# A change to a kernel

A Trainium2 kernel in raw Bass. Each change is traced through the code before it is run; then its result is given, and at the end why.

## The inputs

From the reference program:

~~~python
D_MODEL = 1024
BATCH = 1
SEQ = 512
DEPTH = 1
MLA_HEADS = 8
MLA_NOPE = 64
MLA_ROPE = 32
MLA_V = 64
MLA_QK = MLA_NOPE + MLA_ROPE
MLA_Q_RANK = 384
MLA_KV_RANK = 256
ROPE_THETA = 10000.0
NSA_HEADS = 8
NSA_KV_HEADS = 2
NSA_GROUP = NSA_HEADS // NSA_KV_HEADS
NSA_HEAD_DIM = 64
N_BRANCH = 3
CMP_BLOCK = 32
CMP_STRIDE = 16
CMP_HIDDEN = 128
SEL_BLOCK = 64
SEL_TOP_N = 16
WINDOW = 512
FORCE_SCORE = 1e4
REL_BUCKETS = 32
REL_MAX_DIST = 128
D_FF = 4 * D_MODEL
Q_BLOCK = 128
SEL_Q_BLOCK = 64
EPS = 1e-6
MLA_OUT = MLA_HEADS * MLA_V
NSA_OUT = NSA_HEADS * NSA_HEAD_DIM
MIX_WIDTH = MLA_OUT + NSA_OUT
IN_SPLIT_SIZES = (MLA_Q_RANK, MLA_KV_RANK, MLA_ROPE, NSA_HEADS * NSA_HEAD_DIM,
                  2 * N_BRANCH * NSA_KV_HEADS * NSA_HEAD_DIM, N_BRANCH * NSA_HEADS)
D_IN = sum(IN_SPLIT_SIZES)
kernel_name = "hymba_mla_nsa_hybrid_block"
_drawn_inputs = setup_inputs
def setup_inputs(seed: int = 0) -> dict:
    key = jax.random.key(seed)
    ks = jax.random.split(key, 21)
    L = DEPTH
    def nrm(k, shape, scale):
        return jax.random.normal(k, shape, jnp.float32) * scale
    def gain(k, shape):
        return 1.0 + 0.01 * jax.random.normal(k, shape, jnp.float32)
    return {
        "x": nrm(ks[0], (BATCH, SEQ, D_MODEL), 1.0),
        "ln1_g": gain(ks[1], (L, D_MODEL)),
        "w_in": nrm(ks[2], (L, D_MODEL, D_IN), D_MODEL ** -0.5),
        "mla_cq_norm_g": gain(ks[3], (L, MLA_Q_RANK)),
        "mla_ckv_norm_g": gain(ks[4], (L, MLA_KV_RANK)),
        "mla_w_uq": nrm(ks[5], (L, MLA_Q_RANK, MLA_HEADS * MLA_QK), MLA_Q_RANK ** -0.5),
        "mla_w_ukv": nrm(ks[6], (L, MLA_KV_RANK, MLA_HEADS * (MLA_NOPE + MLA_V)), MLA_KV_RANK ** -0.5),
        "mla_q_gain": gain(ks[7], (L, MLA_QK)),
        "mla_k_gain": gain(ks[8], (L, MLA_QK)),
        "nsa_q_gain": gain(ks[9], (L, NSA_HEAD_DIM)),
        "nsa_k_gain": gain(ks[10], (L, N_BRANCH, NSA_HEAD_DIM)),
        "nsa_cmp_pe": nrm(ks[11], (L, 2, CMP_BLOCK, NSA_HEAD_DIM), 0.1),
        "nsa_cmp_w1": nrm(ks[12], (L, 2, CMP_BLOCK * NSA_HEAD_DIM, CMP_HIDDEN), (CMP_BLOCK * NSA_HEAD_DIM) ** -0.5),
        "nsa_cmp_w2": nrm(ks[13], (L, 2, CMP_HIDDEN, NSA_HEAD_DIM), CMP_HIDDEN ** -0.5),
        "rel_bias": nrm(ks[14], (REL_BUCKETS, NSA_HEADS), 0.5),
        "grp_norm_mla": gain(ks[15], (L, MLA_OUT)),
        "grp_norm_nsa": gain(ks[16], (L, NSA_OUT)),
        "w_o": nrm(ks[17], (L, MIX_WIDTH, D_MODEL), MIX_WIDTH ** -0.5),
        "ln2_g": gain(ks[18], (L, D_MODEL)),
        "w_up": nrm(ks[19], (L, D_MODEL, D_FF), D_MODEL ** -0.5),
        "w_down": nrm(ks[20], (L, D_FF, D_MODEL), D_FF ** -0.5),
    }
def setup_inputs(seed=0):
    import zlib
    import numpy as np
    out = dict(_drawn_inputs(seed))
    spreads = {}
    factors = {'ln1_g': 4.749,
     'mla_cq_norm_g': 8.0,
     'mla_ckv_norm_g': 7.623,
     'mla_q_gain': 8.0,
     'mla_k_gain': 8.0,
     'nsa_q_gain': 8.0,
     'nsa_k_gain': 8.0,
     'grp_norm_mla': 8.0,
     'grp_norm_nsa': 8.0,
     'ln2_g': 7.643}
    for name, (base, spread) in spreads.items():
        noise = np.random.default_rng([zlib.crc32(name.encode()), seed]).standard_normal(out[name].shape)
        drawn = base * np.exp(spread * noise) if base else spread * noise
        out[name] = __import__('jax').numpy.asarray(drawn.astype(out[name].dtype))
    for name, factor in factors.items():
        out[name] = (out[name] * factor).astype(out[name].dtype)
    return out
~~~

## The kernel

This version passes the check below. Parts that the changes do not touch are left out, as marked.

~~~python
from contextlib import ExitStack
import concourse.bass as bass
import numpy as np
from concourse import mybir
F32 = mybir.dt.float32
F32R = mybir.dt.float32r
ALU = mybir.AluOpType
ACT = mybir.ActivationFunctionType
AX = mybir.AxisListType
P = 128
D_MODEL, SEQ, D_FF = 1024, 512, 4096
NT = SEQ // P
KD = D_MODEL // P
HEADS = 8
NOPE, ROPE, QK, VD = 64, 32, 96, 64
Q_RANK, KV_RANK = 384, 256
HD = 64
CMP_BLOCK, CMP_STRIDE, CMP_HIDDEN = 32, 16, 128
N_CMP = SEQ // CMP_STRIDE - 1
# ... lines 20 to 55 left out
PIECES = weight_pieces()
# ... lines 57 to 64 left out
class Signal:
# ... lines 66 to 68 left out
    def mark(self, key=0):
        self.count += self.step
        self.known[self.name, key] = self.count
        return self.sem, self.step
    def at(self, key=0):
        return self.sem, self.known.get((self.name, key), self.step)
UNITS = [("mla", t, h) for t in range(NT) for h in range(HEADS)]
# ... lines 76 to 82 stand in the diff
HEADS_AT = {1: QK_ROWS[-2], 5: QK_ROWS[-1]}
# ... lines 84 to 94 stand in the diff
ROWS = [(b, t) for b in ("nkv", "cmp") for t in range(NT)]
def unit_of(row, piece_):
    return 2 + (4 * row + piece_) * 27 // 32
ROW_END = [unit_of(r, 3) for r in range(len(ROWS))]
NORM_AT = {ROW_END[0]: ("nkv", 0), ROW_END[1]: ("nkv", 1), 9: ("nq", 3), ROW_END[2]: ("nkv", 2), ROW_END[3]: ("nkv", 3),
           16: ("nq", 2), 19: ("nq", 1), 22: ("nq", 0)}
NORMS = list(NORM_AT.values())
NQ_BLOCKS = {0: [(0, 0), (0, 1)], 1: [(0, 2), (0, 3)], 2: [(1, 0)], 3: [(1, 1), (1, 2), (1, 3)]}
for _t in range(NT):
# ... lines 104 to 114 left out
def last_user(piece):
    what, i, _, _ = PIECES[piece]
# ... lines 117 to 129 left out
for _m, _n in enumerate(SPLITS[RING:]):
# ... lines 131 to 140 left out
    else:
        SPLIT_AFTER.setdefault(_g, []).append(_n)
MIX_AT = {9: 0, 15: 1, 20: 2, 23: 3}
KC_AT, VC_AT, KT_AT = 19, 27, 25
TAIL = 3 * P
# ... lines 146 to 151 stand in the diff
    if _name == "rel":
        CONST_LOADED = _at
    CONST_AT[_name] = (_at, _n)
    _at += _n
CONST_COLS = _at
def build(nc, a, out, known):
    with ExitStack() as ctx:
        base = (nc.sbuf_base + 63) // 64 * 64
        top = [base]
        def place(name, cols, dt=F32, at=None, parts=P):
            off = top[0] if at is None else at
            if at is None:
                top[0] += cols * 4
            assert off + cols * 4 <= nc.sbuf_usable_end, (name, off)
            return nc.alloc_sbuf_tensor_at(name, [parts, cols], dt, offset=off)[:, :]
        def psum(name):
            return ctx.enter_context(nc.psum_tensor(name, [P, 512], F32))[:, :]
        def signal(name, step=1):
            return Signal(nc, ctx, name, known, step)
# ... lines 171 to 183 left out
        n_v = place("n_v", NT * 2 * P).rearrange("p (t b n) -> p t b n", t=NT, b=2)
        r_bias = top[0]
        bias = place("bias", HEADS * SEQ).rearrange("p (h s) -> p h s", h=HEADS)
        r_bias_c = top[0]
        bias_c = place("bias_c", NT * 2 * P).rearrange("p (t g n) -> p t g n", t=NT, g=2)
# ... lines 189 to 195 stand in the diff
        square = place("square", 512)
        r_onsa = top[0]
        o_nsa = place("o_nsa", 2 * 512).rearrange("p (b n) -> p b n", b=2)
        r_mask = top[0] + 4 * CONST_AT["mask"][0]
# ... lines 200 to 205 left out
        o_mla = place("o_mla", NT * 512, at=r_mla).rearrange("p (t n) -> p t n", t=NT)
# ... lines 207 to 225 left out
        v_diag = place("v_diag", 2 * 256, at=r_mk + 12288).rearrange("p (g n) -> p g n", g=2)
# ... lines 227 to 229 left out
        kc_row = place("kc_row", HD, at=r_mk + 15872, parts=64)
        kc_sq = place("kc_sq", HD, at=r_mk + 16128, parts=64)
        r_mv = r_mk + 16384
        gain_ln2 = place("gain_ln2", D_MODEL, at=r_nk)
        q_pairs = [place(f"q_pairs{i}", HEADS * P, F32R, at=r).rearrange("p (h s) -> p h s", h=HEADS)
# ... lines 235 to 241 stand in the diff
        sq_b = place("sq_b", 2 * 512, at=r_work + 4096).rearrange("p (b n) -> p b n", b=2)
        def const(name, parts=P):
            at, n = CONST_AT[name]
# ... lines 245 to 249 left out
        ident = const("ident")
# ... lines 251 to 266 left out
        D, T, S, O = banks[0:2], banks[2:4], banks[4:6], banks[6:8]
        TD = T + D
# ... lines 269 to 277 left out
        piece_used, taps_used = signal("piece_used"), signal("taps_used")
        dense_done, turned = signal("dense_done"), signal("turned")
        scores, mixed = signal("scores"), signal("mixed")
        pair_hi, pair_lo = signal("pair_hi"), signal("pair_lo")
        squares, copied, turn_hi = signal("squares"), signal("copied"), signal("turn_hi")
# ... lines 283 to 288 stand in the diff
        y_done = signal("y_done")
        rsqrt_done, pool_step, roped = signal("rsqrt_done"), signal("pool_step"), signal("roped")
        o_summed, mix_done = signal("o_summed"), signal("mix_done")
        vec_dram = nc.dram_tensor("bias_by_distance", [HEADS, VEC], F32, kind="Internal").ap()
        def bank_of(kind, key):
            return known.get(("bank", kind, key), 0)
        def raw_free(n):
            what, i, _, split = PIECES[n]
# ... lines 297 to 299 left out
        def used_by(n):
            what, i, _, _ = PIECES[n]
            last = {"uq": Q_RANK // P, "ukv": KV_RANK // P, "wo": 2}.get(what, 4)
            if what[0] == "up":
                return dense_done.at((*what, i))
            if what[0] == "down":
                return mixed.at((*what, NT - 1)) if i == UP_HALF // 2 - 1 else piece_used.at(n)
            if i % last < last - 1:
                return piece_used.at(n)
# ... lines 309 to 314 stand in the diff
            return (D + T) if (half + c) % 2 == 0 else (S + O)
        def backwards(tiles):
            return tiles[:, :, ::-1]
        block = ctx.enter_context(nc.Block())
        @block.sync
        def _(sp):
            def load_x(t):
                sp.dma_start(x[:, t, :], a["x"][t * P:(t + 1) * P, :]).then_inc(*x_in[t].mark())
            sp.dma_start(gain_row, a["gain_ln1"]).then_inc(*gain1_in.mark())
            for n, (what, i, width, split) in enumerate(PIECES):
                if n < NT:
                    load_x(n)
                if n >= RAW:
                    sp.wait_ge(*raw_free(n - RAW))
# ... lines 329 to 334 stand in the diff
                    sp.dma_start(gain_c, a["gain_c"]).then_inc(*gainc_in.mark())
                if n == 4:
                    sp.dma_start(consts[:, P:CONST_LOADED], a["consts"][:, P:]).then_inc(*consts_in.mark())
            for t in range(NT):
                for c in range(2):
                    sp.wait_ge(*y_done.at((t, c)))
                    sp.dma_start(out[t * P:(t + 1) * P, c * 512:(c + 1) * 512],
                                 x[:, t, c * 512:(c + 1) * 512]).then_inc(*y_out.mark((t, c)))
            sp.wait_ge(*y_out.at((NT - 1, 1)))
        @block.gpsimd
        def _(pool):
# ... lines 346 to 349 left out
            def rsqrt(key, out_, in_, width, after=None):
                pool.tensor_scalar(in_, in_, 1.0 / width, EPS, ALU.mult, ALU.add).then_inc(*pool_step.mark(("ms", key)))
# ... lines 352 to 360 left out
            pool.tensor_scalar(const("g_q"), const("g_q"), -float(QK) ** -0.5, 1.0, ALU.mult, ALU.mult).then_inc(*pool_step.mark("gq"))
            pool.tensor_scalar(const("g_nq"), const("g_nq"), -float(HD) ** -0.5, 1.0, ALU.mult, ALU.mult).then_inc(*pool_step.mark("gnq"))
# ... lines 363 to 385 left out
            def rotate(name, t):
                tab = tab_q if name == "uq" else tab_k
                row = qk_row[:, t % 2, :].rearrange("p (h n) -> p h n", h=HEADS)
                fin = qk_out.rearrange("p (h n) -> p h n", h=HEADS)
                tmp = rope_t.rearrange("p (h n) -> p h n", h=HEADS)
# ... lines 391 to 466 left out
        def _(act):
# ... lines 468 to 553 left out
            for i, (name, t) in enumerate(QK_ROWS):
                n, w = (QK, QK) if name == "uq" else (NOPE, NOPE + VD)
                row = qk_row[:, t % 2, :].rearrange("p (h n) -> p h n", h=HEADS)
# ... lines 557 to 568 left out
                for c in range(2):
                    if i >= 2:
                        act.wait_ge(*roped.at(QK_ROWS[i - 2]))
                    if name == "ukv":
                        act.activation(m_v[:, t, 4 * c * VD:(4 * c + 4) * VD].rearrange("p (h n) -> p h n", h=4),
                                       src[c][:, :, NOPE:], ACT.Copy).then_inc(*copied.mark(("v", t, c)))
                    act.activation(row[:, 4 * c:4 * c + 4, 0:n], src[c][:, :, 0:n], ACT.Copy).then_inc(*copied.mark((name, t, c)))
# ... lines 576 to 585 left out
            def exp_unit(n):
                kind, t, h = UNITS[n]
                nk = 2 * P if kind == "cmp" else (t + 1) * P
# ... lines 589 to 591 left out
                if kind == "cmp":
                    act.activation(p_buf[:, n % 2, 0:nk], s_buf[:, n % 2, 0:nk], ACT.Exp, scale=-1.0).then_inc(*probs.mark(n))
                else:
                    m, d = (h + 8 * out_of(n)) % 16, h + 8 * (out_of(n) % 4)
                    act.activation(p_buf[:, n % 2, 0:nk], s_buf[:, n % 2, 0:nk], ACT.Exp, scale=-1.0,
                                   bias=neg_max[:, m:m + 1], accum_out=den[:, d:d + 1]).then_inc(*probs.mark(n))
            def pt_out(n):
# ... lines 599 to 607 stand in the diff
                act.wait_ge(*scaled.at(("nkv", NT - 2 + t // 2)))
                act.activation(raw_cmp[:, t, :], bank[:, 0:256], ACT.Copy).then_inc(*copied.mark(("raw", t)))
                act.activation(gates[:, t, :], bank[:, 256:280], ACT.Exp, scale=-1.0).then_inc(*copied.mark(("cmp", t)))
            def norm_in(key):
# ... lines 612 to 624 left out
                act.activation(n_v[:, t, :, :], src[:, :, 1, :], ACT.Copy).then_inc(*copied.mark(("nv", t)))
                act.activation(two_b(raw_row[:, t % 2, :]), src[:, :, 0, :], ACT.Copy).then_inc(*copied.mark(key))
            def pair_his(n):
                if n in PAIR_KEYS:
                    t = PAIR_KEYS[n]
                    cols = slice(t * P, (t + 1) * P)
                    act.wait_ge(*dense_done.at(("cmp", t)))
# ... lines 632 to 636 left out
                if n in PAIR_QUERIES:
                    t = PAIR_QUERIES[n]
                    dst = q_pairs[t % 2]
                    if n >= N_MLA:
                        act.wait_ge(*(mixed.at(N_MLA - 1) if t == 2 else scores.at(UNITS.index(("win", t + 2, HEADS - 1)))))
                    act.wait_ge(*dve_step.at(("turned", ("nq", t))))
                    act.activation(dst[0:64, 0:4, :], n_q[0:64, :, t * P:(t + 1) * P], ACT.Copy)
                    act.activation(dst[0:64, 4:8, :], n_q[64:128, :, t * P:(t + 1) * P], ACT.Copy)
                    act.activation(dst[64:128, 4:8, :], n_q[64:128, :, t * P:(t + 1) * P], ACT.Copy).then_inc(*pair_hi.mark(("q", t)))
            def mla_step(n):
# ... lines 647 to 649 left out
                if n - 1 in NORM_AT:
                    norm_in(NORM_AT[n - 1])
                if n - 1 in ROW_END[NT:]:
# ... lines 653 to 658 stand in the diff
                for i in range(2):
                    act.activation(tap_planes[0:HD, 2 * i:2 * i + 2, t * P:(t + 1) * P], bank[HD * i:HD * i + HD, :, :],
                                   ACT.Copy).then_inc(*copied.mark(("taps", t, i)))
            def mix_square(g, t):
                src = o_mla[:, t, :] if g == 0 else o_nsa[:, t % 2, :]
# ... lines 664 to 675 left out
            last = len(UNITS)
            for n in range(last + 6):
                if n - 3 >= 0 and n - 3 < last and (n - 3) % 2 == 0:
# ... lines 679 to 684 stand in the diff
                    mla_step(n)
                if u in (1, 3, 5, 7):
                    top_taps(u // 2)
                if u in (6, 8, 10, 12):
                    act.wait_ge(*o_used.at(("mla", u // 2 - 3)))
                    mix_square(0, u // 2 - 3)
                if u in (15, 19):
                    kv = (u - 15) // 4
                    act.wait_ge(*dve_step.at(("z", kv)))
                    act.activation(z_buf[:, 1, kv, :], z_buf[:, 0, kv, :], ACT.Exp, scale=-1.0).then_inc(*exp_small.mark(kv))
# ... lines 695 to 706 stand in the diff
                for m in SPLIT_AT_UNIT.get(n, ()):
                    split_hi(m)
                for t in (3, 2):
                    if u == LN2_AT[t][0]:
# ... lines 711 to 713 left out
            act.wait_ge(*o_used.at(("cmp", 0)))
# ... lines 715 to 722 left out
            for half in range(2):
                for f in range(UP_HALF):
# ... lines 725 to 731 left out
                    act.activation(a_hi[:, f, :], sq_b[:, f % 2, :], ACT.Copy).then_inc(*a_hi_done.mark((half, f)))
# ... lines 733 to 736 left out
        def _(dve):
# ... lines 738 to 786 left out
                dve.tensor_copy(bias_vec[:, lo:hi], TD[bank_of("T", ("vec", j))][32 * j:32 * j + 8, 0:hi - lo]).then_inc(*dve_step.mark(f"vec{j}"))
# ... lines 788 to 831 left out
            def head_rows(name, t):
                n, tab = (QK, tab_q) if name == "uq" else (NOPE, tab_k)
                rs = rs_row[:, 8 * (t % 2):8 * (t % 2) + 8]
                row = qk_row[:, t % 2, :].rearrange("p (h n) -> p h n", h=HEADS)
# ... lines 836 to 850 left out
                dve.tensor_tensor(fin, row, tab[:, t, 0:QK].unsqueeze(1).to_broadcast([P, HEADS, QK]),
                                  ALU.mult).then_inc(*dve_step.mark(("gain", name, t)))
# ... lines 853 to 865 left out
            def low_unit(n):
                kind, t, h = UNITS[n]
                b, nk = n % 2, (t + 1) * P
# ... lines 869 to 872 left out
                if kind == "cmp":
# ... lines 874 to 883 left out
                    dve.tensor_tensor(s3, s3, nm.unsqueeze(2).to_broadcast([P, HEADS, NC]), ALU.subtract).then_inc(*lows.mark(n))
                    return
                m = (h + 8 * out_of(n)) % 16
                other = const("mask")[:, SEQ - nk:] if kind == "mla" else bias[:, h, SEQ - nk:]
                dve.tensor_tensor_reduce(s_buf[:, b, 0:nk], bank[:, 0:nk], other, 1.0, LEAST, ALU.add, ALU.min,
                                         neg_max[:, m:m + 1]).then_inc(*lows.mark(n))
            def pt_out(n):
# ... lines 891 to 902 stand in the diff
                if kind == "cmp":
                    dve.wait_ge(*dve_step.at(("den", t)))
                dve.tensor_scalar(d, d, 1e-30, None, ALU.max).then_inc(*dve_step.mark(("d1", kind, t)))
                dve.wait_ge(*dve_step.at(("d1", kind, t)))
                dve.reciprocal(r, d).then_inc(*dve_step.mark(("d2", kind, t)))
                dve.wait_ge(*dve_step.at(("d2", kind, t)))
                if kind != "mla":
                    j = ("cmp", "sel", "win").index(kind)
# ... lines 911 to 923 stand in the diff
                    if i >= 2 and PARTS[i - 2][1]:
# ... lines 925 to 931 stand in the diff
                        dve.tensor_tensor(o_nsa[:, t % 2, :], o_nsa[:, t % 2, :], tmp, ALU.add).then_inc(*o_used.mark((kind, t)))
            def nsa_sum(key):
                j = NORMS.index(key) % 2
                n = 8 if key[0] == "nq" else 4
# ... lines 936 to 938 left out
            def nsa_row(key):
# ... lines 940 to 944 left out
                row = (nq_row if b == "nq" else raw_row[:, t % 2, 0:n * HD]).rearrange("p (h n) -> p h n", h=n)
                dve.wait_ge(*rsqrt_done.at(key))
                if b == "nq":
                    heads = lambda r: r.rearrange("p r (u n) -> p r u n", u=2)
                    dve.tensor_tensor(heads(nq_row.rearrange("p (r n) -> p r n", r=4)), heads(n_q[:, :, t * P:(t + 1) * P]),
                                      rs.rearrange("p (r u) -> p r u", r=4).unsqueeze(3).to_broadcast([P, 4, 2, HD]), ALU.mult).then_inc(*dve_step.mark(("nr", key)))
                else:
                    dve.wait_ge(*copied.at(key))
                    dve.tensor_tensor(row, row, rs.unsqueeze(2).to_broadcast([P, n, HD]), ALU.mult).then_inc(*dve_step.mark(("nr", key)))
# ... lines 954 to 961 left out
                if b == "nq":
                    gain = const("g_nq").unsqueeze(1).unsqueeze(1).to_broadcast([P, 2, 4, HD])
                    dve.tensor_tensor(fin.rearrange("p (r g n) -> p g r n", r=4, g=2), row.rearrange("p (g r) n -> p g r n", g=2),
                                      gain, ALU.mult).then_inc(*scaled.mark(key))
                else:
                    gain = const("g_nk")[:, HD:3 * HD].rearrange("p (b n) -> p b n", b=2).unsqueeze(2).to_broadcast([P, 2, 2, HD])
                    dve.tensor_tensor(fin[:, 0:256].rearrange("p (b g n) -> p b g n", b=2, g=2), row.rearrange("p (b g) n -> p b g n", b=2),
                                      gain, ALU.mult).then_inc(*scaled.mark(key))
            def nsa_turned(key):
# ... lines 971 to 975 left out
                dve.tensor_copy(dst, backwards(src) if b == "nq" else src).then_inc(*dve_step.mark(("turned", key)))
            def gate_row(t):
                dve.wait_ge(*copied.at(("cmp", t)))
# ... lines 979 to 1000 left out
                                      ALU.subtract).then_inc(*pair_lo.mark(("q", t)))
            dve.wait_ge(*pool_step.at("gnq"))
# ... lines 1003 to 1010 stand in the diff
                    nsa_row(NORM_AT[n - 3])
                if n - 1 in NORM_AT:
                    nsa_sum(NORM_AT[n - 1])
                if n - 1 in ROW_END[NT:]:
                    gate_row(ROW_END.index(n - 1) - NT)
                for m in UNIT_SPLITS.get(n, ()):
                    split_lo(SPLITS[m])
            def low_taps(t):
                bank = TD[bank_of("T", ("taps", t))][:, 0:2 * P].rearrange("p (j s) -> p j s", j=2)
                lo = int(t == 0)
                for i in range(2):
                    dve.wait_ge(*copied.at(("taps", t, i)))
                    dve.tensor_copy(tap_planes[HD:P, 2 * i:2 * i + 2, t * P - 1 + lo:(t + 1) * P - 1],
                                    bank[HD * i:HD * i + HD, :, lo:]).then_inc(*dve_step.mark(("taps", t, i)))
# ... lines 1025 to 1027 left out
            def compress(u):
                if u == KC_AT:
                    dve.wait_ge(*turned.at("kc"))
                    dve.tensor_copy(kc_row, S[1][0:64, TAIL:TAIL + HD]).then_inc(*dve_step.mark("kc0"))
                    dve.wait_ge(*dve_step.at("kc0"))
                    dve.tensor_tensor(kc_sq, kc_row, kc_row, ALU.mult).then_inc(*dve_step.mark("kc1"))
                    dve.wait_ge(*dve_step.at("kc1"))
                    dve.tensor_reduce(kc_ss[0:64, :], kc_sq, AX.X, ALU.add).then_inc(*dve_step.mark("kc_ss"))
                if u == VC_AT:
                    dve.wait_ge(*turned.at("vc"))
                    for h in range(4):
                        ps = slice(32 * h, 32 * h + 32)
                        dve.tensor_copy(v_diag[ps, :, HD * h:HD * h + HD],
                                        S[1][0:NC, TAIL:TAIL + 2 * HD].rearrange("p (g n) -> p g n", g=2)).then_inc(*dve_step.mark(("vd", h)))
                if u == KT_AT - 1:
                    dve.wait_ge(*rsqrt_done.at("kc"))
                    dve.scalar_tensor_tensor(kc_sq, kc_row, kc_rs[0:64, :], const("g_nk", 64)[:, 0:HD], ALU.mult, ALU.mult).then_inc(*dve_step.mark("kc2"))
# ... lines 1045 to 1056 left out
                    dve.tensor_copy(gates, TD[bank_of("T", "gates")][:, 0:NT * 24].rearrange("p (t n) -> p t n", t=NT)).then_inc(*dve_step.mark("gates"))
# ... lines 1058 to 1060 left out
                    dve.tensor_copy(bias_c[:, :, g, :], TD[bank_of("T", ("bc", g))].rearrange("p (t n) -> p t n", t=NT)).then_inc(*dve_step.mark(("bc", g)))
# ... lines 1062 to 1064 left out
                if u in (14, 18):
# ... lines 1066 to 1070 left out
                    dve.tensor_scalar(z_buf[:, 0, kv, :], bank[:, 0:2 * N_CMP], pe_col[:, kv:kv + 1], None, ALU.add).then_inc(*dve_step.mark(("z", kv)))
                if u in (16, 21):
# ... lines 1073 to 1077 left out
                    dve.reciprocal(z_buf[:, 2, kv, :], e).then_inc(*dve_step.mark(("e2", kv)))
# ... lines 1079 to 1081 left out
                    if kv == 0:
                        dve.wait_ge(*pool_step.at("zeros"))
                        dve.tensor_tensor(hid_k.rearrange("p (g c) -> p g c", g=2)[:, :, 0:N_CMP], z, r, ALU.mult).then_inc(*dve_step.mark("hid_k"))
                    else:
                        dve.tensor_tensor(hid_v[:, :, 0:N_CMP], z, r, ALU.mult).then_inc(*dve_step.mark("hid_v"))
                if u - 2 in MIX_AT:
                    mix_lows(0, MIX_AT[u - 2])
            def residual(g, t, c):
# ... lines 1090 to 1095 left out
                dve.tensor_tensor(xs, D[bank_of("D", ("wo", g, t, c))], xs, ALU.add).then_inc(*x2_done.mark((g, t, c)))
            last = len(UNITS)
            for n in range(last + 9):
# ... lines 1099 to 1107 left out
                if n < last:
                    low_unit(n)
                compress(n - N_MLA)
# ... lines 1111 to 1130 stand in the diff
                        dve.wait_ge(*gain2_in.at())
                        ln2_rows(t)
                    if n - N_MLA == LN2_AT[t][2]:
# ... lines 1134 to 1136 left out
            dve.tensor_scalar(mix_row[:, 1, :], o_nsa[:, 0, :], rs_mix[:, NT:NT + 1], None, ALU.mult).then_inc(*mixed_last.mark())
# ... lines 1138 to 1146 left out
            for half in range(2):
                for f in range(UP_HALF):
# ... lines 1149 to 1151 left out
                    dve.tensor_tensor(sq_b[:, f % 2, :], relu_b[:, f % 2, :], relu_b[:, f % 2, :], ALU.mult).then_inc(*sq_done.mark((half, f)))
# ... lines 1153 to 1155 left out
                for c in range(2):
                    for i in range(UP_HALF // 2):
                        after(("down", half, c, i))
                    for t in range(NT):
                        dve.wait_ge(*mixed.at(("down", half, c, t)))
# ... lines 1161 to 1163 left out
                        done = y_done.mark((t, c)) if half else x2_done.mark(("part", c, t))
                        dve.tensor_tensor(xs, down_banks(half, c)[t], xs, ALU.add).then_inc(*done)
        @block.tensor
        def _(pe):
# ... lines 1168 to 1189 left out
            def turn(key, tiles, freed_by, kind="T", step=P):
# ... lines 1191 to 1318 left out
            def compress_tail(u):
                if u == KC_AT:
                    pe.wait_ge(*dve_step.at("hid_k"))
                    pe.matmul(S[1][0:64, TAIL:TAIL + HD], hid_k, const("w2")[:, 0:HD], start=True, stop=True).then_inc(*turned.mark("kc"))
# ... lines 1323 to 1327 left out
                if u == KT_AT:
                    pe.wait_ge(*dve_step.at("kc2"))
                    pe.transpose(S[1][0:64, TAIL:TAIL + 64], kc_sq, ident[0:64, 0:64]).then_inc(*turned.mark("kcT"))
            def score_unit(n):
                kind, t, h = UNITS[n]
                nk = (t + 1) * P
                bank = S[n % 2]
                if n >= 2:
                    pe.wait_ge(*(dve_step.at(("c0", UNITS[n - 2][1])) if UNITS[n - 2][0] == "cmp" else lows.at(n - 2)))
                if n - 2 - N_MLA in TAIL_READ:
                    pe.wait_ge(*dve_step.at(TAIL_READ[n - 2 - N_MLA]))
                compress_tail(n - N_MLA)
                if n < 2:
                    pe.wait_ge(*copied.at(("nq", n)))
                if kind == "mla":
                    if h % 4 == 0:
                        pe.wait_ge(*copied.at(("turned", ("ukv", t, h // 4))))
# ... lines 1345 to 1349 left out
                else:
# ... lines 1351 to 1354 left out
                    pe.matmul(bank[:, 0:nk], q_pairs[t % 2][:, h, :], act_hi[:, at, 0:nk], start=True, stop=False)
                    ins = pe.matmul(bank[:, 0:nk], q_pairs[t % 2][:, h, :], act_lo[:, at, 0:nk], start=False, stop=True)
                ins.then_inc(*scores.mark(n))
            def turn_unit(n):
                kind, t, h = UNITS[n]
# ... lines 1360 to 1384 stand in the diff
                turn(key, [o_nsa[:, NORMS.index(key) % 2, k * P:(k + 1) * P] for k in range(4 if b == "nq" else 2)], (dve_step, ("turned", key)))
            def turn_taps(t):
                turn(("taps", t), [raw_cmp[:, t, j * P:(j + 1) * P] for j in range(2)], (dve_step, ("taps", t, 1)), kind="D")
# ... lines 1388 to 1403 left out
            def turn_mix(g, t):
                pe.wait_ge(*(mixed_last.at() if (g, t) == (1, 0) else mix_done.at((g, t))))
                turn(("mix", g, t), [mix_row[:, MIXES.index((g, t)) % 2, k * P:(k + 1) * P] for k in range(4)],
                     (turn_lo, ("mix", g, t)), kind="D")
            def compress(u):
                if u == 0:
                    pe.wait_ge(*copied.at(("cmp", NT - 1)))
# ... lines 1411 to 1453 left out
            last = len(UNITS)
            for n in range(last + 10):
# ... lines 1456 to 1461 left out
                if n < N_MLA:
                    for r, key in enumerate(ROWS):
                        here = [i for i in range(4) if unit_of(r, i) == n]
                        if here:
                            project(*key, here)
                if n in TURN_AT:
# ... lines 1468 to 1480 stand in the diff
                    if n - N_MLA == LN2_AT[t][2]:
                        turn_ln("ln2", t, kind="D")
                if n == last + 6:
                    pe.wait_ge(*turn_lo.at(("ln2", 2, 1)))
                    up(0, 0, slice(2 * P, SEQ))
# ... lines 1486 to 1497 left out
            for half in range(2):
                for f in range(0 if half else STARTED, UP_HALF):
# ... lines 1500 to 1503 left out
                    up(half, f, slice(0, SEQ)).then_inc(*dense_done.mark(("up", half, f)))
# ... lines 1505 to 1543 left out
    return np.eye(P, dtype=np.float32), mask, rope.reshape(P, -1), onehot
def kernel(**inputs):
# ... lines 1546 to 1552 left out
    for n, (what, i, width, _) in enumerate(PIECES):
# ... lines 1554 to 1556 left out
        elif what in ("uq", "ukv"):
# ... lines 1558 to 1570 left out
    ident, mask, rope, onehot = shape_constants()
# ... lines 1572 to 1584 left out
    for _ in range(2):
        nc = bacc.Bacc("TRN2", target_bir_lowering=False, num_devices=1)
        ins = {k: nc.dram_tensor(k, x.shape, mybir.dt.from_np(x.dtype), kind="ExternalInput").ap() for k, x in arrays.items()}
# ... lines 1588 to 1591 left out
~~~

## The check

Each version is built for the chip and then run in the instruction-level simulator with its race detector on. The run must end, and the outputs must be finite and agree with the reference within bounds. A version can fail by a data race, a semaphore race, a deadlock, NaN or inf, wrong values, a read of memory that it has not written, or a refusal by the build. The simulator fills memory that was never written with NaN and refuses most reads of bytes that still belong to an earlier tile. The race detector takes semaphore waits and drains, with what follows from them, as order. Queue order serves between TensorE's matmuls and transposes, except in the row-tile case below; on another engine it does not order a compute instruction's write after an earlier compute instruction's read, whatever the distance. It also counts as data races, when nothing orders them, two engines on one PSUM bank and 32-partition quadrant, reads included; two matmuls from different row tiles of one tiling mode into one bank and quadrant; and two Pool instructions in which different Q7 cores both read or both write the same 16 partitions, the cores being counted from each operand's start partition. A wait on an engine's compute instruction covers its earlier compute instructions. Most reads of SBUF or PSUM bytes last written under another tensor's name are refused, padding included.

## Change 1, to the kernel above

~~~diff
--- before.py
+++ after.py
@@ -76,7 +76,7 @@
 N_MLA = len(UNITS)
 for _b, _t in (("sel", 3), ("win", 3), ("sel", 2), ("win", 2), ("cmp", 3), ("sel", 1), ("cmp", 2), ("win", 1), ("cmp", 1),
                ("sel", 0), ("win", 0), ("cmp", 0)):
-    UNITS += [(_b, _t, h) for h in range(1 if _b == "cmp" else HEADS)]
+    UNITS += [(_b, _t, h) for h in ([0] if _b == "cmp" else range(HEADS) if (_b, _t) == ("win", 0) else (0, 4, 1, 5, 2, 6, 3, 7))]
 OUTS = list(dict.fromkeys(u[0:2] for u in UNITS))
 QK_ROWS = [(b, t) for b in ("uq", "ukv") for t in range(NT)]
 TURN_AT = {4: QK_ROWS[-2], 8: QK_ROWS[-1]}
@@ -84,11 +84,11 @@
 PARTS = [o for o in OUTS if o[0] in ("win", "cmp")]
 MIXES = [(0, t) for t in range(NT)] + [(1, t) for t in reversed(range(NT))]
 WO_JOBS = [(g, t, c) for g, t in ((0, 0), (0, 1), (0, 2), (0, 3), (1, 3), (1, 2), (1, 1), (1, 0)) for c in range(2)]
-WO_UNITS = [28, 28, 29, 29, 31, 31, 32, 32, 32, 33, 33, 34, 36, 37, 38, 41, 46, 47, 49, 52, 54, 56, 56, 57, 64, 68, 70, 72]
+WO_UNITS = [28, 28, 29, 29, 31, 31, 32, 32, 32, 33, 33, 34, 36, 37, 38, 41, 46, 47, 49, 52, 55, 56, 56, 57, 66, 68, 70, 72]
 WO_AT = {}
 for _n, _u in enumerate(WO_UNITS):
     WO_AT.setdefault(_u, []).append((*WO_JOBS[_n // 2], _n % 2))
-LN2_AT = {3: (56, 60, 62), 2: (62, 68, 69)}
+LN2_AT = {3: (56, 60, 64), 2: (62, 68, 69)}
 STARTED = 3
 WO_LAST = {0: NT - 1, 1: 0}
 WO_SPLIT = {0: 17 - N_MLA, 1: 27 - N_MLA, 2: 30 - N_MLA, 3: 20, 4: 29, 5: 38, 6: 40, 7: 42}
@@ -146,6 +146,21 @@
 TAIL_READ = {KC_AT: "kc0", VC_AT: ("vd", 3), KT_AT: "k_cmp"}
 def out_of(n):
     return OUTS.index(UNITS[n][0:2])
+def paired(m):
+    return OUTS[m][0] != "cmp" and OUTS[m] != ("win", 0)
+FIRST_OF = [min(n for n in range(len(UNITS)) if out_of(n) == m) for m in range(len(OUTS))]
+LAST_OF = [max(n for n in range(len(UNITS)) if out_of(n) == m) for m in range(len(OUTS))]
+LAST_PAIRED = {LAST_OF[m]: m for m in range(len(OUTS)) if paired(m)}
+OUT_BANK, _bank = [], 1
+for _m, (_kind, _) in enumerate(OUTS):
+    OUT_BANK.append(1 - _bank)
+    if _kind != "cmp":
+        _bank = 1 - _bank
+BANK_BEFORE = [max((k for k in range(m) if OUT_BANK[k] == OUT_BANK[m]), default=None) for m in range(len(OUTS))]
+def second_of_pair(n):
+    return (n - FIRST_OF[out_of(n)]) % 2 == 1
+def product_unit(n):
+    return n if not paired(out_of(n)) or second_of_pair(n) else n + 1
 CONST_AT, _at = {}, 0
 for _name, _n in (("ident", P), ("mask", SEQ), ("rope", NT * 64), ("g_q", QK), ("g_k", QK), ("g_nq", HD), ("g_nk", 3 * HD),
                   ("pe", 2 * CMP_BLOCK // 2), ("w2", 2 * HD), ("g_grp", D_MODEL // P), ("rel", HEADS)):
@@ -189,7 +204,11 @@
         r_work = top[0]
         s_buf = place("s_buf", 2 * 512).rearrange("p (b n) -> p b n", b=2)
         p_buf = place("p_buf", 2 * 512).rearrange("p (b n) -> p b n", b=2)
-        pt_buf = place("pt_buf", 2 * 512).rearrange("p (b n) -> p b n", b=2)
+        pt_all = place("pt_buf", 2 * 512)
+        pt_buf = pt_all.rearrange("p (b n) -> p b n", b=2)
+        pt_half = pt_all.rearrange("p (b n) -> p b n", b=4)
+        pt_far = place("pt_far", 2 * 512, at=base).rearrange("p (b n) -> p b n", b=2)
+        o_t_far = place("o_t_far", 512, at=base + 4096)
         raw_all = place("raw_row", 2 * 512)
         raw_row = raw_all.rearrange("p (b n) -> p b n", b=2)
         raw_cmp = raw_all.rearrange("p (t n) -> p t n", t=NT)
@@ -235,7 +254,9 @@
                    for i, r in enumerate((r_mv + 4096, r_mla + 8192))]
         mix_row = place("mix_row", 2 * 512, at=r_mla + 12288).rearrange("p (b n) -> p b n", b=2)
         gate_t = place("gate_t", SEQ, at=r_bias_c, parts=24)
-        z_buf = place("z_buf", 3 * 2 * 2 * N_CMP, at=r_mask).rearrange("p (a b n) -> p a b n", a=3, b=2)
+        z_buf = place("z_buf", 3 * 2 * 2 * N_CMP, at=r_mask + SEQ * 4).rearrange("p (a b n) -> p a b n", a=3, b=2)
+        o_t = place("o_t", 512, at=r_mask)
+        pt_mv = place("pt_mv", 2 * 512, at=r_mv).rearrange("p (b n) -> p b n", b=2)
         a_hi = place("a_hi", UP_HALF * SEQ, F32R, at=r_mla).rearrange("p (f s) -> p f s", f=UP_HALF)
         a_lo = place("a_lo", UP_HALF * SEQ, F32R, at=r_mla + UP_HALF * SEQ * 4).rearrange("p (f s) -> p f s", f=UP_HALF)
         relu_b = place("relu_b", 2 * 512, at=r_work).rearrange("p (b n) -> p b n", b=2)
@@ -283,6 +304,7 @@
         probs, relu_done, a_hi_done = signal("probs"), signal("relu_done"), signal("a_hi_done")
         act_pt, exp_small = signal("act_pt"), signal("exp_small")
         summed, scaled, turn_lo = signal("summed"), signal("scaled"), signal("turn_lo")
+        ot_copied = signal("ot_copied")
         lows, dve_pt, o_used = signal("lows"), signal("dve_pt"), signal("o_used")
         mixed_last = signal("mixed_last")
         dve_step, x2_done, sq_done, a_lo_done = signal("dve_step"), signal("x2_done"), signal("sq_done"), signal("a_lo_done")
@@ -309,6 +331,19 @@
             return dense_done.at(last_user(n))
         def up_bank(half, f):
             return ((S + O) if half == 0 else (D + T))[f % 4]
+        def pt_of(n):
+            i = n % 4
+            if n < 2 * HEADS:
+                return pt_half[:, i, :]
+            if i >= 2:
+                return pt_buf[:, i - 2, :]
+            return pt_far[:, i, :] if n < N_MLA + 4 else pt_mv[:, i, :]
+        def pt_last(n):
+            if n < 4 or n in (2 * HEADS, 2 * HEADS + 1):
+                return None
+            return {2 * HEADS + 2: 2 * HEADS - 1, 2 * HEADS + 3: 2 * HEADS - 1, N_MLA + 4: N_MLA - 1, N_MLA + 5: N_MLA - 1}.get(n, n - 4)
+        def o_t_of(m):
+            return o_t_far if m < NT - 1 else o_t
         def latent_bank(t):
             return (S + O)[t]
         def down_banks(half, c):
@@ -329,6 +364,7 @@
                 sp.dma_start(raw[:, n % RAW, 0:width], a["weights"][n, :, 0:width]).then_inc(*raw_in[n % RAW].mark(n))
                 if n == X_AGAIN:
                     sp.wait_ge(*scaled.at(("nq", 0)))
+                    sp.wait_ge(*mixed.at(N_MLA + 1))
                     for t in range(NT):
                         sp.dma_start(x[:, t, :], a["x"][t * P:(t + 1) * P, :]).then_inc(*x_back.mark(t))
                 if n == 3:
@@ -599,9 +635,9 @@
                 kind, t, h = UNITS[n]
                 nk = 2 * P if kind == "cmp" else (t + 1) * P
                 act.wait_ge(*turned.at(("p", n)))
-                if n >= 2:
-                    act.wait_ge(*mixed.at(n - 2))
-                act.activation(pt_buf[:, n % 2, 0:nk], TD[bank_of("T", ("p", n))][:, 0:nk], ACT.Copy).then_inc(*act_pt.mark(n))
+                if pt_last(n) is not None:
+                    act.wait_ge(*mixed.at(product_unit(pt_last(n))))
+                act.activation(pt_of(n)[:, 0:nk], TD[bank_of("T", ("p", n))][:, 0:nk], ACT.Copy).then_inc(*act_pt.mark(n))
             def compress_in(t):
                 act.wait_ge(*dense_done.at(("cmp", t)))
                 bank = D[bank_of("D", ("cmp", t))]
@@ -653,6 +689,9 @@
                     compress_in(ROW_END.index(n - 1) - NT)
                 for m in UNIT_SPLITS.get(n, ()):
                     split_hi(SPLITS[m])
+            def ot_out(m):
+                act.wait_ge(*mixed.at(LAST_OF[m]))
+                act.activation(o_t_of(m), O[OUT_BANK[m]], ACT.Copy).then_inc(*ot_copied.mark(m))
             def top_taps(t):
                 act.wait_ge(*turned.at(("taps", t)))
                 bank = TD[bank_of("T", ("taps", t))][:, 0:2 * P].rearrange("p (j s) -> p j s", j=2)
@@ -679,6 +718,8 @@
                     pt_out(n - 3)
                 if n - 1 >= 0 and n - 1 < last:
                     exp_unit(n - 1)
+                if n - 5 in LAST_PAIRED:
+                    ot_out(LAST_PAIRED[n - 5])
                 u = n - N_MLA
                 pair_his(n)
                 if n < N_MLA:
@@ -695,12 +736,12 @@
                 if u - 1 in MIX_AT:
                     t = MIX_AT[u - 1]
                     to_hi(("mix", 0, t), act_hi[:, 0:4, t * P:(t + 1) * P], 4, P)
-                done = n - 5
+                done = n - 8
                 if done >= N_MLA and (done < last) and UNITS[done][0] == "cmp" and UNITS[done][1] > 0:
                     t = UNITS[done][1]
                     act.wait_ge(*o_summed.at(("cmp", t)))
                     mix_square(1, t)
-                done = n - 10
+                done = n - 12
                 if done >= N_MLA and UNITS[done][0] == "cmp" and UNITS[done][1]:
                     t = UNITS[done][1]
                     to_hi(("mix", 1, t), act_hi[:, 4:8, t * P:(t + 1) * P], 4, P)
@@ -891,12 +932,13 @@
                 kind, t, h = UNITS[n]
                 nk = 2 * P if kind == "cmp" else (t + 1) * P
                 dve.wait_ge(*turned.at(("p", n)))
-                if n >= 2:
-                    dve.wait_ge(*mixed.at(n - 2))
-                dve.tensor_copy(pt_buf[:, n % 2, 0:nk], TD[bank_of("T", ("p", n))][:, 0:nk]).then_inc(*dve_pt.mark(n))
+                if pt_last(n) is not None:
+                    dve.wait_ge(*mixed.at(product_unit(pt_last(n))))
+                dve.tensor_copy(pt_of(n)[:, 0:nk], TD[bank_of("T", ("p", n))][:, 0:nk]).then_inc(*dve_pt.mark(n))
             def out_row(kind, t):
                 m = OUTS.index((kind, t))
-                bank = O[m % 2].rearrange("p (h n) -> p h n", h=HEADS)
+                bank = O[OUT_BANK[m]].rearrange("p (h n) -> p h n", h=HEADS)
+                heads = lambda row: row.rearrange("p (h n) -> p h n", h=HEADS)
                 d, r = den[:, 8 * (m % 4):8 * (m % 4) + 8], rden[:, 8 * (m % 4):8 * (m % 4) + 8]
                 n = max(i for i, u in enumerate(UNITS) if u[0] == kind and u[1] == t)
                 dve.wait_ge(*probs.at(n))
@@ -911,13 +953,17 @@
                     dve.tensor_tensor(r, r, gates[:, t, 8 * j:8 * j + 8], ALU.mult).then_inc(*dve_step.mark(("d3", kind, t)))
                     dve.wait_ge(*dve_step.at(("d3", kind, t)))
                 rb = r.unsqueeze(2).to_broadcast([P, HEADS, HD])
-                dve.wait_ge(*mixed.at(n))
+                if paired(m) and kind != "mla":
+                    bank = O[OUT_BANK[m]].rearrange("p (r g n) -> p g r n", r=4, g=2)
+                    heads = lambda row: row.rearrange("p (g r n) -> p g r n", g=2, r=4)
+                    rb = r.rearrange("p (g r) -> p g r", g=2).unsqueeze(3).to_broadcast([P, 2, 4, HD])
+                dve.wait_ge(*(turned.at(("orow", kind, t)) if paired(m) else mixed.at(n)))
                 if kind == "mla":
-                    dve.tensor_tensor(o_mla[:, t, :].rearrange("p (h n) -> p h n", h=HEADS), bank, rb, ALU.mult).then_inc(*o_used.mark((kind, t)))
+                    dve.tensor_tensor(heads(o_mla[:, t, :]), bank, rb, ALU.mult).then_inc(*o_used.mark((kind, t)))
                 elif kind == "sel":
                     if t < 2:
                         dve.wait_ge(*mix_done.at((1, t + 2)))
-                    dve.tensor_tensor(o_nsa[:, t % 2, :].rearrange("p (h n) -> p h n", h=HEADS), bank, rb, ALU.mult).then_inc(*o_used.mark((kind, t)))
+                    dve.tensor_tensor(heads(o_nsa[:, t % 2, :]), bank, rb, ALU.mult).then_inc(*o_used.mark((kind, t)))
                 else:
                     i = PARTS.index((kind, t))
                     tmp = raw_row[:, i % 2, :]
@@ -925,7 +971,7 @@
                         dve.wait_ge(*o_summed.at(PARTS[i - 2]))
                     elif i >= 2:
                         dve.wait_ge(*o_used.at(PARTS[i - 2]))
-                    dve.tensor_tensor(tmp.rearrange("p (h n) -> p h n", h=HEADS), bank, rb, ALU.mult).then_inc(*dve_step.mark(("o", kind, t)))
+                    dve.tensor_tensor(heads(tmp), bank, rb, ALU.mult).then_inc(*dve_step.mark(("o", kind, t)))
                     if t == 0:
                         dve.wait_ge(*dve_step.at(("o", kind, t)))
                         dve.wait_ge(*o_used.at(("sel" if kind == "win" else "win", t)))
@@ -1003,8 +1049,6 @@
             def mla_step(n):
                 if n in HEADS_AT:
                     head_rows(*HEADS_AT[n])
-                if n % 8 == 5 and n >= 8:
-                    out_row("mla", n // 8 - 1)
                 if n - 5 in NORM_AT:
                     nsa_turned(NORM_AT[n - 5])
                 if n - 3 in NORM_AT:
@@ -1111,20 +1155,16 @@
                 pair_los(n)
                 if n < N_MLA:
                     mla_step(n)
-                if n == N_MLA + 5:
-                    out_row("mla", NT - 1)
-                done = n - 5
-                if done >= N_MLA and done < last:
-                    kind, t, h = UNITS[done]
-                    if kind == "cmp" or h == HEADS - 1:
-                        out_row(kind, t)
+                for m, at in enumerate(LAST_OF):
+                    if n == at + (7 if paired(m) else 5):
+                        out_row(*OUTS[m])
                 for m in SPLIT_AT_UNIT.get(n - 1, ()):
                     split_lo(m)
                 for g, t, c, j in WO_AT.get(n - N_MLA, ()):
                     if j:
                         residual(g, t, c)
-                done = n - 11
-                if done >= N_MLA and done < last and UNITS[done][0] == "cmp":
+                done = n - 13
+                if done >= N_MLA and done < last and UNITS[done][0] == "cmp" and UNITS[done][1]:
                     mix_lows(1, UNITS[done][1])
                 for t in (3, 2):
                     if n - N_MLA == LN2_AT[t][1]:
@@ -1360,25 +1400,47 @@
                 pe.wait_ge(*probs.at(n))
                 count = 2 if kind == "cmp" else t + 1
                 turn(("p", n), [p_buf[:, n % 2, j * P:(j + 1) * P] for j in range(count)], (act_pt if n % 2 == 0 else dve_pt, n))
+            def out_bank_free(m):
+                if m < 2:
+                    pe.wait_ge(*copied.at(("nq", 2 + m)))
+                    return
+                k2, t2 = OUTS[BANK_BEFORE[m]]
+                pe.wait_ge(*(o_used.at((k2, t2)) if k2 in ("mla", "sel") else dve_step.at(("o", k2, t2))))
             def mix_unit(n):
                 kind, t, h = UNITS[n]
                 m = out_of(n)
-                bank = O[m % 2]
+                bank = O[OUT_BANK[m]]
                 pe.wait_ge(*(act_pt if n % 2 == 0 else dve_pt).at(n))
-                if m < 2 and h == 0:
-                    pe.wait_ge(*copied.at(("nq", 2 + m)))
-                if m >= 2 and (h == 0 or kind == "cmp"):
-                    k2, t2 = OUTS[m - 2]
-                    pe.wait_ge(*(o_used.at((k2, t2)) if k2 in ("mla", "sel") else dve_step.at(("o", k2, t2))))
+                if n == FIRST_OF[m]:
+                    out_bank_free(m)
                 if kind == "cmp":
                     for g in range(2):
-                        ins = pe.matmul(bank[:, 256 * g:256 * g + 256], pt_buf[:, n % 2, g * P:(g + 1) * P], v_diag[:, g, :], start=True, stop=True)
+                        ins = pe.matmul(bank[:, 256 * g:256 * g + 256], pt_of(n)[:, g * P:(g + 1) * P], v_diag[:, g, :], start=True, stop=True)
                 else:
                     for j in range(t + 1):
+                        v = n_v[:, j, int(kind == "win"), HD * (h // 4):HD * (h // 4) + HD]
+                        ins = pe.matmul(bank[:, 64 * h:64 * h + 64], pt_of(n)[:, j * P:(j + 1) * P], v, start=j == 0, stop=j == t)
+                ins.then_inc(*mixed.mark(n))
+            def mix_pair(n):
+                kind, t, _ = UNITS[n]
+                m = out_of(n)
+                at = P * ((n - FIRST_OF[m]) // 2)
+                pe.wait_ge(*(act_pt if n % 2 == 0 else dve_pt).at(n))
+                pe.wait_ge(*(dve_pt if n % 2 == 0 else act_pt).at(n + 1))
+                if n == FIRST_OF[m]:
+                    out_bank_free(m)
+                for j in range(t + 1):
+                    for i in range(2):
+                        h = UNITS[n + i][2]
                         v = m_v[:, j, h * VD:(h + 1) * VD] if kind == "mla" else \
                             n_v[:, j, int(kind == "win"), HD * (h // 4):HD * (h // 4) + HD]
-                        ins = pe.matmul(bank[:, 64 * h:64 * h + 64], pt_buf[:, n % 2, j * P:(j + 1) * P], v, start=j == 0, stop=j == t)
-                ins.then_inc(*mixed.mark(n))
+                        ins = pe.matmul(O[OUT_BANK[m]][64 * i:64 * i + 64, at:at + P], v, pt_of(n + i)[:, j * P:(j + 1) * P], start=j == 0, stop=j == t)
+                ins.then_inc(*mixed.mark(n + 1))
+            def turn_out(m):
+                pe.wait_ge(*ot_copied.at(m))
+                for c in range(4):
+                    ins = pe.transpose(O[OUT_BANK[m]][:, c * P:(c + 1) * P], o_t_of(m)[:, c * P:(c + 1) * P], ident)
+                ins.then_inc(*turned.mark(("orow", *OUTS[m])))
             def turn_nsa(key):
                 b, t = key
                 pe.wait_ge(*scaled.at(key))
@@ -1468,13 +1530,19 @@
                     turn_heads(*TURN_AT[n])
                 compress(n - N_MLA)
                 if n - 4 >= 0 and n - 4 < last:
-                    mix_unit(n - 4)
+                    if not paired(out_of(n - 4)):
+                        mix_unit(n - 4)
+                    elif second_of_pair(n - 4):
+                        mix_pair(n - 5)
                 if n - 2 >= 0 and n - 2 < last:
                     turn_unit(n - 2)
+                if n - 6 in LAST_PAIRED:
+                    turn_out(LAST_PAIRED[n - 6])
                 if n - 4 in NORM_AT:
                     turn_nsa(NORM_AT[n - 4])
-                if n - 9 >= N_MLA and n - 9 < last and UNITS[n - 9][0] == "cmp":
-                    turn_mix(1, UNITS[n - 9][1])
+                for t in range(NT):
+                    if n == UNITS.index(("cmp", t, 0)) + (11 if t else 9):
+                        turn_mix(1, t)
                 for job in WO_AT.get(n - N_MLA, ()):
                     project_out(*job)
                 for t in (3, 2):
~~~

### Trace

1. Hunks in order.
- UNITS: paired NSA heads in order 0,4,1,5,2,6,3,7, except `("win", 0)` and cmp.
- `WO_UNITS` 54→55 and 64→66; `LN2_AT[3]` 62→64.
- New tables `paired`, `FIRST_OF`, `LAST_OF`, `OUT_BANK`, `BANK_BEFORE`, `product_unit`.
- Buffers `pt_half`, `pt_far`, `o_t_far` (at `base`), `o_t` (`r_mask`), `pt_mv` (`r_mv`); `z_buf` moves up 2048 bytes.
- Signal `ot_copied`; `pt_of`, `pt_last`, `o_t_of`; SP also waits `mixed.at(N_MLA + 1)`.
- ACT and DVE `pt_out`, new `ot_out`, later mix steps, `out_row` with permuted views.
- PE `mix_pair`, `turn_out`, `out_bank_free`, later `turn_mix`.

2. Numbering: mla 0..31, sel3 32..39, win3 40..47, sel2 48..55, win2 56..63, cmp3 64, sel1 65..72, cmp2 73, win1 74..81, cmp1 82, sel0 83..90, win0 91..98, cmp0 99. `last` = 100. Outs m = 0..15.

3. Does the pair product compute the right thing? Stationary `v` is [128 keys, 64] and moving `pt` is [128 keys, 128 queries], so the output is [64, 128] at partitions `64 * i`. Column tiles 0 and 64 are legal starts, and N=128 fits the bank. The interleaved groups i=0 and i=1 both use `start=j == 0`. The Trainium skill's PSUM page says `first_mm` clears bank × written quadrants; these groups own quadrants 0-1 and 2-3, so neither clears the other. A later pair clears bits of finished columns only, not their data. Both have one row tile (K=128), so the row-tile collision does not arise.

4. Head layout. `turn_out` turns block c into columns 128c + 64i + n. For mla, head = 2c+i, matching `(h n)`. For NSA, pair c holds heads c and c+4, so the bank is `(r g n)`, viewed as `p g r n`; `r` is split `(g r)` and the destination likewise. These agree. win0 keeps natural heads and the untransposed product, and `paired` excludes it in all places.

5. PSUM banks. OUT_BANK runs 0,1,0,1,0,1,0,1 for m=0..7, then cmp3 0, sel1 0, cmp2 1, win1 1, cmp1 0, sel0 0, win0 1, cmp0 0. BANK_BEFORE: 8→6, 9→8, 10→7, 11→10, 12→9, 13→12, 14→11, 15→13. Could a cmp product land in a bank awaiting `turn_out`? win2 (bank 1) turns at PE loop 69, and cmp3 uses bank 0 at 68. sel1 (bank 0) turns at 78, and cmp2 uses bank 1 at 77. win1 (bank 1) turns at 87, cmp1 uses bank 0 at 86. No overlap.

6. Can `out_bank_free` block for ever? m=9's pair is at PE 70; it needs `("o", "cmp", 3)` from DVE 69, which needs `mixed(64)` from PE 68. m=11: PE 79, needs DVE 78. m=13: PE 88, DVE 87. m=14: PE 95, DVE 88. m=15: PE 103, DVE 97. All go backwards in time.

7. Transpose handshake. `ot_out` runs at ACT LAST+5 on `mixed(LAST)` from PE LAST+4; `turn_out` at PE LAST+6 on `ot_copied`; `out_row` at DVE LAST+7 on `turned("orow")`. ACT has finished reading the bank before PE rewrites it, and PE before DVE reads. Is `o_t` overwritten early? `ot_out(m)` waits `mixed(LAST_m)`, issued at least 8 units after LAST of m-1, hence behind `turn_out(m-1)`. Ordered.

8. P slots. n=0..3 need no wait. n=4 waits `product_unit(0)` = 1, issued in PE loop 5, while `turned(("p", 4))` comes in loop 6. Units below 16 have nk ≤ 256, fitting `pt_half`. n=18 covers halves 0,1 and n=19 halves 2,3; both wait `mixed(15)`. n=16,17 go to fresh `pt_far`. n=20 waits 17. n=34 waits 31. n=36,37 switch to `pt_mv` after `mixed(31)`, the last reader of `m_v`; `pt_mv` is 4096 bytes and `q_pairs[0]` starts at `r_mv + 4096`. n=68 waits 64 (cmp), n=69 waits 66. The odd start at 65 is handled: `mix_pair(65)` waits dve_pt(65) and act_pt(66).

9. `Signal.at` answers the bare step for an unmarked key, and the first unit of a pair is now never marked. Does a printed wait name one? `mixed.at(N_MLA - 1)` = 31 and N_MLA+1 = 33 are second units, and so is `LAST_OF[m]` in `ot_out`; `product_unit` maps the slot waits of both `pt_out`, and `out_row` uses `mixed.at(n)` only when unpaired. Omitted lines cannot be checked.

10. `o_t` on the mask: 2048 bytes = SEQ columns. First write is m=3 at ACT loop 36 after `mixed(31)`, which follows probs(31) and lows(31), the last mask read. `z_buf` is 3·2·2·31·4 = 1488 bytes from `r_mask + 2048`; rope 1024, g_q 384, g_k 384 give 1792 before g_nq. First write is at u=14, long after the rotated rows passed through turned scores. The region stays clear of `o_t`.

11. `pt_far` and `o_t_far` occupy `base`..+6144. The owner of those bytes is declared in omitted lines. The added SP wait protects an x reload: the last `pt_far` readers are units 32,33, marked 33, and `turn_out(2)` at PE 29 is earlier on PE. The new wait reaches PE loop 37. If a weight piece behind X_AGAIN is needed before that loop, SP would hold it back; wo pieces are split at 17, 27 and 30. X_AGAIN and the piece order are left out, so this stays an open risk.

12. `out_row` order changes: cmp3 at 69 before win2 at 70; cmp2 78 before sel1 79; cmp1 87 before win1 88. Does a temp slot wait on something later? cmp3 (i=2) waits the win3 sum; cmp1 (i=5) waits the cmp2 sum; win1 (i=4) waits the cmp3 sum; win0 waits the win1 sum. No cycle. sel1 needs `mix_done(1,3)`, whose square is at ACT 72, before 79; sel0 at 97 needs `(1,2)`, squared at 81. The square for cmp1 at ACT 90 follows win1 at 88, which is why it moved.

13. `den` slot reuse: out 13's first exp (ACT loop 84) waits lows(83), and DVE issued out 9's row at 79; a wait on lows covers that. Out 15 (99) against out 11 (row at 88) also closes.

14. Late work: mix_lows at cmp+13 gives u=45, 54, 63; the jobs start at u=46, 55, 66. PE `turn_mix(1, 0)` at 108 lies inside range(110); DVE skips t=0 by the new condition, and cmp0's row runs at 104.

15. Weighing: products, banks, slots and handshakes close in the printed lines. The riskiest new access is the reuse of `x` bytes by `pt_far`/`o_t_far`, closed on its far end by `sp.wait_ge(*mixed.at(N_MLA + 1))`; its near end, and a stall of SP, rest on lines left out. The forecast is a pass, with a deadlock or data race there as the remaining doubt.

Verdict before the run: it passes the check (chance of passing: 75 in 100).

### Result

The version passed the check. It also gave the right result on a Trainium2 chip.

## Why change 1 passed

A near version failed with a data race:

~~~text
PsumBankConflict: PSUM bank conflict (core 0): PE WRITE(bank2) and the earlier Activation READ(bank2) both use PSUM bank 2, partitions 0-31, and nothing orders them: the earlier instruction is Activation instruction #393 and engine PE is only synchronized with Activation instructions through #392.
Prior Instruction I-1572 : ACT Activation wait:S[turned]>=1 out=[dt.float32r@act_hi_53_set+2048:[[4096, 128], [512, 4], [1, 128]]] in=[dt.float32@bank2_set+127:[[512, 128], [128, 4], [-1, 128]], 0, 1, 0] func=ActivationFunctionType.Copy  update:S[turn_hi]++1
[cut]
~~~

From that version to this one:

~~~diff
--- before.py
+++ after.py
@@ -1541,6 +1541,7 @@
                 if n - 4 in NORM_AT:
                     turn_nsa(NORM_AT[n - 4])
-                if n - 11 >= N_MLA and n - 11 < last and UNITS[n - 11][0] == "cmp" and UNITS[n - 11][1]:
-                    turn_mix(1, UNITS[n - 11][1])
+                for t in range(NT):
+                    if n == UNITS.index(("cmp", t, 0)) + (11 if t else 9):
+                        turn_mix(1, t)
                 for job in WO_AT.get(n - N_MLA, ()):
                     project_out(*job)
~~~

The schedule could most easily break at the last mix row. `UNITS.index(("cmp", 0, 0))` is 99. The PE line `if n == UNITS.index(("cmp", t, 0)) + (11 if t else 9):` therefore issues `turn_mix(1, 0)` at n = 108, inside `range(last + 10)`, whose last trip is 109. It waits on `mixed_last`.

The near version's guard used `n - 11`, which reaches unit 99 only at n = 110, past the last trip 109, so `turn_mix(1, 0)` was never issued. Its key was never marked, and the code's `self.known.get((self.name, key), self.step)` then returns the bare step. The message shows this in `wait:S[turned]>=1`, which an early turn already meets.

The output `act_hi_53_set+2048` with steps 512 and 1 is `act_hi[:, 4:8, 0:P]`, the (1, 0) mix planes. `bank_of` likewise falls back to 0, and `TD[0]` is `T[0]`, bank 2, the bank named. That read had no link to its bank's users, so a PE write met it with Activation known only through #392. The message does not name the PE instruction. The rule on one bank and quadrant comes from the message and the PSUM page.

DVE may skip t = 0 in its loop because it calls `mix_lows(1, 0)` after the loop.

The trace in hindsight. The forecast was right. Step 14 decided the place the near version breaks: it put `turn_mix(1, 0)` at 108 inside range(110). One clause of step 14 is false: DVE does not skip t = 0 by the new condition. Its loop is `range(last + 9)`, so n ends at 108 and `done = n - 13` ends at 95, short of unit 99; the loop's end already leaves that row out. The other printed counts hold. Step 9 stated the bare-step fallback but tried it on `mixed` only, not on `turned`, where the near version fell. Step 11 left the owner of the `base` bytes and the SP piece order open; the pass settles both for the simulator, and the chip run gave the right result. Steps 10, 11 and 13 lean on left-out lines, and the reason given in step 12 for moving the square of cmp1 is a guess.

To carry over. When a guard around a producing call is rewritten and `at()` falls back to a bare step for unmarked keys, list every key that is still waited on and confirm that one trip of the loop, or a call outside it, issues its mark, the t = 0 row included.
